# A change to a kernel

A Trainium2 kernel in Tile. Each change is traced through the code before it is run; then its result is given, and at the end why.

## The inputs

From the reference program:

~~~python
D_MODEL = 2048
BATCH = 1
SEQ = 512
DEPTH = 1
PLE_DIM = 256
RMS_EPS = 1e-6
N_HEADS = 16
QK_NOPE_DIM = 128
QK_ROPE_DIM = 64
V_HEAD_DIM = 128
QK_HEAD_DIM = QK_NOPE_DIM + QK_ROPE_DIM
Q_LORA_RANK = 768
KV_LORA_RANK = 512
ROPE_THETA = 10000.0
Q_BLOCK = 128
D_RNN = D_MODEL
RNN_BLOCKS = 16
RNN_BLOCK_DIM = D_RNN // RNN_BLOCKS
CONV_WIDTH = 4
LRU_C = 8.0
PEER_HEADS = 8
N_KEYS = 128
N_EXPERTS = N_KEYS * N_KEYS
PEER_QUERY_DIM = 256
PEER_HALF = PEER_QUERY_DIM // 2
PEER_TOPK = 16
PEER_CHUNK = 128
IN_SPLITS = (Q_LORA_RANK, KV_LORA_RANK, QK_ROPE_DIM, D_RNN, D_RNN, D_MODEL, D_MODEL)
IN_WIDTH = Q_LORA_RANK + KV_LORA_RANK + QK_ROPE_DIM + 2 * D_RNN + 2 * D_MODEL
kernel_name = 'hybrid_mla_rglru_peer_block'
~~~

The reference program's inputs, by name, type and shape:

~~~text
x: float32 [1, 512, 2048]
p: float32 [1, 1, 512, 256]
attn_norm: float32 [1, 2048]
w_in: float32 [1, 2048, 9536]
b_gate: float32 [1, 4096]
q_norm: float32 [1, 768]
w_uq: float32 [1, 768, 3072]
kv_norm: float32 [1, 512]
w_ukv: float32 [1, 512, 4096]
w_attn_o: float32 [1, 2048, 2048]
conv_w: float32 [1, 4, 2048]
conv_b: float32 [1, 2048]
w_rg_a: float32 [1, 16, 128, 128]
b_rg_a: float32 [1, 16, 128]
w_rg_x: float32 [1, 16, 128, 128]
b_rg_x: float32 [1, 16, 128]
lru_lambda: float32 [1, 2048]
w_rnn_o: float32 [1, 2048, 2048]
w_out: float32 [1, 2048, 2048]
ffn_norm: float32 [1, 2048]
w_peer_q: float32 [1, 2048, 2048]
peer_subkeys: float32 [1, 8, 2, 128, 128]
peer_u: float32 [1, 16384, 2048]
peer_v: float32 [1, 16384, 2048]
ple_norm: float32 [1, 2048]
w_ple_gate: float32 [1, 2048, 2048]
w_ple_proj: float32 [1, 256, 2048]
final_norm: float32 [2048]
~~~

## The kernel

This version passes the check below. Parts that the changes do not touch are left out, as marked.

~~~python
from collections import deque
import numpy as np
import concourse.bass as bass
from concourse import mybir
F32 = mybir.dt.float32
F32R = mybir.dt.float32r
I32 = mybir.dt.int32
U32 = mybir.dt.uint32
BF16 = mybir.dt.bfloat16
AF = mybir.ActivationFunctionType
OP = mybir.AluOpType
AX = mybir.AxisListType
PSUM = bass.MemoryType.PSUM
DRAM = bass.MemoryType.DRAM
T = 512
D = 2048
NB = 4
KD = D // 128
# ... lines 19 to 42 stand in the diff
               ("b_rg_a", 16), ("b_rg_x", 16), ("lru_lambda", 16), ("ffn_norm", 16), ("ple_norm", 16),
               ("final_norm", 16)):
    _COLS[_n] = (_off, _k)
    _off += _k
NVEC = _off
def body(tc, A, dbg=None):
    nc = tc.nc
    with (
        tc.tile_pool(name="const", bufs=1) as cp,
        tc.tile_pool(name="gran", bufs=16) as gp,
        tc.tile_pool(name="wts", bufs=2) as wp,
        tc.tile_pool(name="work", bufs=2) as kp,
        tc.tile_pool(name="psum", bufs=2, space=PSUM) as pp,
        tc.tile_pool(name="scratch", bufs=1, space=DRAM) as dp,
        tc.manual_schedule(),
    ):
        Block(tc, A, dbg, cp, gp, wp, kp, pp, dp).run()
class Block:
# ... lines 61 to 67 stand in the diff
        self.later = []
    def gran(self, name, shape=(128, 4, T), dt=F32):
        return self.gp.tile(list(shape), dt, name=name, tag="g8")
    def work(self, name, shape=(128, T), dt=F32):
        return self.kp.tile(list(shape), dt, name=name, tag="w2", bufs=13)
    def small(self, name, shape, dt=F32, bufs=1):
        return self.kp.tile(list(shape), dt, name=name, tag=name, bufs=bufs)
# ... lines 75 to 81 stand in the diff
        if self.dbg is not None and name in self.dbg:
            self.nc.sync.dma_start(self.dbg[name], ap)
    def col(self, name, k):
        return self.vec[:, _COLS[name][0] + k:_COLS[name][0] + k + 1]
    def split(self, hi, lo, src):
        self.nc.scalar.activation(hi, src, AF.Copy)
        self.nc.vector.tensor_tensor(lo, src, hi.bitcast(F32), OP.subtract)
    def split_gain(self, hi, lo, src, g):
        self.nc.scalar.activation(hi, src, AF.Copy, scale=g)
        self.nc.vector.scalar_tensor_tensor(lo, src, g, hi.bitcast(F32), op0=OP.mult, op1=OP.subtract)
# ... lines 92 to 94 left out
    def square_sum(self, acc, src, first, eng=None):
        nc = self.nc
        if first:
            nc.scalar.activation(acc, src, AF.Square)
        else:
            sq = self.work("sq")
            nc.scalar.activation(sq, src, AF.Square)
            (eng or nc.vector).tensor_tensor(acc, acc, sq, OP.add)
    def rstd(self, out, acc, dim, nb=NB):
        nc = self.nc
        ps = self.bank("sm")
        accs = acc if isinstance(acc, list) else [acc]
        for tb in range(nb):
            for i, a in enumerate(accs):
                nc.tensor.matmul(ps[:, tb:tb + 1], a[:, tb * 128:(tb + 1) * 128], self.ones[:, 0:1], start=i == 0,
                                 stop=i == len(accs) - 1)
        v = self.small("rv", (128, NB))[:, :nb]
        nc.vector.tensor_scalar(v, ps[:, 0:nb], 1.0 / dim, EPS, OP.mult, OP.add)
        r = self.small("rr", (128, NB))[:, :nb]
# ... lines 114 to 116 left out
        for tb in range(nb):
            nc.vector.tensor_scalar(dg[:, tb], self.ident, r[:, tb:tb + 1], None, op0=OP.mult)
        yield 1.0
        ps = self.bank("sm")
        for tb in range(nb):
            nc.tensor.matmul(ps[:, tb * 128:(tb + 1) * 128], self.ones, dg[:, tb], start=True, stop=True)
        R = self.work("R", (128, nb * 128))
        nc.scalar.activation(R, ps[:, :nb * 128], AF.Copy)
# ... lines 125 to 140 stand in the diff
                    x[1]()
            self.credit = 0.0
            self.background(4.0)
    def defer(self, quarters, fn):
        self.later.append([quarters, fn])
    def quarter(self, us, rate):
        self.background(us)
        self.steps = self.steps + rate if self.attn else 0.0
        while self.attn and self.steps >= 1.0:
            self.steps -= 1.0
            for h in list(self.attn)[:2]:
# ... lines 152 to 154 left out
                if next(h[1], self) is self:
                    self.attn.remove(h)
        due = [x for x in self.later if x[0] <= 0]
        self.later = [x for x in self.later if x[0] > 0]
        for x in self.later:
# ... lines 160 to 166 left out
    def split_hi(self, un):
# ... lines 168 to 170 left out
        self.nc.scalar.activation(un["hi"], un["raw"], AF.Copy)
    def split_lo(self, un):
        n = un.get("n", 2048)
        c = int(n * un.get("pool", 0.3))
        for eng, x in ((self.nc.gpsimd, slice(0, c)), (self.nc.vector, slice(c, n))):
            if x.stop > x.start:
                eng.tensor_tensor(un["lo"][:, x], un["raw"][:, x], un["hi"][:, x].bitcast(F32), OP.subtract)
    def run_units(self, units):
        nc = self.nc
        n = len(units)
        for u, un in enumerate(units):
            if u > 0 and "post" in units[u - 1]:
                units[u - 1]["post"]()
            if "start" in un:
                un["start"]()
            if u + 2 < n and not un.get("late"):
                self.load(units[u + 2])
            parts = un["mms"](un["hi"], un["lo"])
            for s in range(4):
# ... lines 190 to 196 left out
                if s == 2 and un.get("late"):
                    self.load(units[u + 2])
                if "step" in un:
                    un["step"](s)
                self.quarter(un.get("bg", 6.0) / 4.0, un.get("rate", 1.0))
        if "post" in units[-1]:
            units[-1]["post"]()
    def proj_unit(self, w, src, post, K=KD, n=T, bank="acc", **kw):
        hold = {}
        def mms(hi, lo):
            ps = hold["ps"] = self.bank(bank)
            wk = kcols(hi, lo, K)
            return chunks(mm_list(ps[:, :n], [(wk[k], src(k)) for k in range(K)]))
        return dict(w=w, mms=mms, post=lambda: post(hold["ps"]), **kw)
    def run(self):
        nc, A = self.nc, self.A
        units = self.mixer_units() + self.attention_units()
        units += self.out_units(units) + self.peer_units() + self.ple_units()
        self.vec = self.const("vec", (128, NVEC))
        self.ident = self.const("ident", (128, 128))
        self.ident_r = self.const("ident_r", (128, 128), F32R)
        self.ones = self.const("ones", (128, 128))
        self.mask_b = self.const("mask_b", (128, 128), BF16)
        self.ident_b = self.const("ident_b", (128, 128), BF16)
        self.mhalf = self.const("mhalf", (128, NB))
        self.iota = self.const("iota", (128, 128))
        xg = [self.gran("xg") for _ in range(4)]
        nc.sync.dma_start(self.vec, A["vecs"])
        self.load(units[0])
        for g in range(4):
            nc.sync.dma_start(xg[g], A["xT"][:, 4 * g:4 * g + 4])
        self.load(units[1])
        nc.sync.dma_start(self.ident, A["ident"])
        mtmp = self.work("mtmp", (128, 128))
        nc.sync.dma_start(mtmp, A["mask"])
        nc.sync.dma_start(self.iota, A["iota"])
        nc.vector.memset(self.mhalf, -0.5)
        nc.vector.memset(self.ones, 1.0)
        nc.scalar.activation(self.small("warm", (128, NB)), self.mhalf, AF.Sigmoid)
        self.split_hi(units[0])
        self.split_lo(units[0])
        units[1]["pool"] = 0
        self.zh, self.zl = [], []
        accs = [self.work("ssum"), self.work("ssum")]
        for g in range(4):
            self.zh.append(self.gran("zh", dt=F32R))
            self.zl.append(self.gran("zl", dt=F32R))
            for j in range(4):
                self.split_gain(self.zh[g][:, j], self.zl[g][:, j], xg[g][:, j], self.col("attn_norm", 4 * g + j))
# ... lines 246 to 248 left out
            for x in {0: (0,), 1: (), 2: (1,), 3: (2, 3)}[g]:
                for j in range(4):
                    eng, acc = (nc.gpsimd, accs[0]) if j < 2 else (nc.vector, accs[1])
                    new = x == 0 and j % 2 == 0
                    sq = acc if new else self.work("sq")
                    if j == 0:
                        eng.tensor_tensor(sq, xg[x][:, j], xg[x][:, j], OP.mult)
                    else:
                        nc.scalar.activation(sq, xg[x][:, j], AF.Square)
# ... lines 258 to 263 stand in the diff
        first = units[0].pop("post")
        stats = self.rstd(self.R, accs, D)
        for q in (5, 6, 7):
            self.defer(q, lambda: next(stats))
        self.defer(7, first)
        self.defer(14, lambda: self.bg.append(self.softplus()))
# ... lines 270 to 272 left out
    def zsrc(self, k):
        return self.zh[k // 4][:, k % 4], self.zl[k // 4][:, k % 4]
    def softplus(self):
        nc = self.nc
        lam = self.vec[:, _COLS["lru_lambda"][0]:_COLS["lru_lambda"][0] + 16]
        self.sp8, self.nsp8 = self.const("sp8", (128, 16)), self.const("nsp8", (128, 16))
        e, y, y2, s = (self.small(n, (128, 16)) for n in ("spe", "spy", "spy2", "sps"))
        nc.scalar.activation(e, lam, AF.Abs)
        nc.scalar.activation(e, e, AF.Exp, scale=-1.0)
        nc.vector.tensor_scalar(y, e, 2.0, None, op0=OP.add)
# ... lines 283 to 286 left out
        for c in (15, 13, 11, 9, 7, 5, 3, 1):
            nc.vector.tensor_tensor(s, s, y2, OP.mult)
            nc.vector.tensor_scalar(s, s, 1.0 / c, None, op0=OP.add)
# ... lines 290 to 293 left out
        nc.vector.scalar_tensor_tensor(s, s, 2.0, y2, op0=OP.mult, op1=OP.add)
# ... lines 295 to 297 left out
    def mixer_units(self):
        nc, A = self.nc, self.A
        self.y_d = self.dram("y_d", (4, 128, 4, T))
        self.gates_d = self.dram("gates_d", (32, 128, T))
# ... lines 302 to 308 left out
        lat_units.append(self.proj_unit(A["w_in"][42], self.zsrc, self.kr_post))
        lat_units += [self.lat_unit(0, m, 6, 32, "q_norm", 768) for m in range(6)]
        first = lat_units[0]
        def tables():
            self.rope_g = self.gran("rope_g", (128, 2, T))
            nc.sync.dma_start(self.rope_g[:, 0], A["rope_c"])
            nc.sync.dma_start(self.rope_g[:, 1], A["rope_s"])
            self.lat = [self.gran("lat", dt=F32R) for _ in range(5)]
        first["start"] = tables
        units += lat_units
        units += [self.proj_unit(A["w_in"][43 + m], self.zsrc, self.gate_post(m)) for m in range(32)]
        return units
    def xr_unit(self, grp, g, j):
        nc, A = self.nc, self.A
        m = 4 * g + j
        def post(ps):
            if j == 0:
                grp.update(xc=self.gran("xc"), rg=self.gran("rg"), ig=self.gran("ig"))
# ... lines 327 to 329 left out
            nc.vector.tensor_scalar(x_, xr, self.col("conv_w", 48 + m), self.col("conv_b", m), OP.mult, OP.add)
            for w in (2, 1, 0):
                nc.vector.scalar_tensor_tensor(x_[:, 3 - w:], xr[:, :T - 3 + w], self.col("conv_w", 16 * w + m),
                                               x_[:, 3 - w:], op0=OP.mult, op1=OP.add)
            xh, xl = self.work("th", dt=F32R), self.work("tl", dt=F32R)
            graw = self.work("graw", (128, 256))
            nc.sync.dma_start(graw, A["w_rg"][m])
            self.defer(0, lambda: self.split(xh, xl, x_))
# ... lines 338 to 351 left out
    def yr_unit(self, grp, g, j):
        nc, A = self.nc, self.A
        def post(ps):
# ... lines 355 to 394 left out
    def lat_unit(self, off, m, K, base, gname, dim):
        nc, A = self.nc, self.A
        def post(ps):
# ... lines 398 to 415 left out
    def rope(self, dst_h, dst_l, src):
# ... lines 417 to 420 left out
        def rest():
# ... lines 422 to 433 left out
    def gate_post(self, m):
        nc = self.nc
        def post(ps):
# ... lines 437 to 452 left out
    def unit_a(self, pair, hp):
        nc = self.nc
        hold = {}
        def mms(hi, lo):
# ... lines 457 to 460 left out
        def step(s):
# ... lines 462 to 466 left out
        def post():
            qk = pair["qk0"] = self.gran("qk", (128, 4, T), F32R)
            self.split(qk[:, 0], qk[:, 1], hold["q"])
        return dict(w=self.A["w_uq"][hp][:, :1536], n=1536, mms=mms, post=post, step=step, rate=1.0)
    def unit_b(self, pair, hp):
        hold = {}
        def mms(hi, lo):
# ... lines 474 to 480 left out
            for th in range(2):
                ps = hold["v"][th] = self.bank("acc" if th == 0 else "tr")
                for tb in (2 * th, 2 * th + 1):
                    pairs = []
                    for k in range(4):
                        ch, cl = self.ckv(k)
                        ts = slice(tb * 128, (tb + 1) * 128)
# ... lines 488 to 499 left out
        def step(s):
# ... lines 501 to 507 left out
        def post():
            v_split(1)
            self.attn.append([0, self.attend(pair, hp, 0)])
        return dict(w=self.A["w_ukv"][hp], mms=mms, post=post, step=step, rate=1.5)
    def unit_c(self, pair, hp):
        def post(ps):
# ... lines 514 to 516 left out
    def attend(self, pair, hp, j):
        nc = self.nc
        scale = 192.0 ** -0.5
        qk, qr, vv = pair["qk%d" % j], pair["qr"], pair["vv"]
        hb = slice(64 * j, 64 * j + 64)
        P = []
        pg = self.gran("pg", (128, 2048))
        def scores(i):
# ... lines 525 to 527 left out
            mms = []
# ... lines 529 to 539 left out
            sm = self.small("sme", (128, 1), bufs=4)
            nc.scalar.activation(pt, ps[:, :n], AF.Exp, bias=mx, scale=scale, accum_out=sm)
            P.append((pt, sm))
        def normed(i):
            pt, sm = P[i]
# ... lines 545 to 592 left out
    def out_units(self, before):
        nc, A = self.nc, self.A
# ... lines 595 to 623 left out
        def rnn_unit(m):
# ... lines 625 to 632 left out
            def post(ps):
# ... lines 634 to 637 left out
        def attn_unit(m):
# ... lines 639 to 647 left out
            def post(ps):
# ... lines 649 to 654 left out
        def out_unit(m):
            def start():
# ... lines 657 to 659 left out
                if m == 12:
                    pr = self.gran("pr", (128, 2, T))
                    self.psp = self.gran("psp", (128, 4, T), F32R)
                    nc.sync.dma_start(pr, A["pT"])
                    self.defer(6, lambda: self.split(self.psp[:, 0:2], self.psp[:, 2:4], pr))
            def post(ps):
                d = self.h1[m // 4][:, m % 4]
                nc.vector.tensor_tensor(d, ps, d, OP.add)
# ... lines 668 to 670 left out
                if m % 4 == 3:
                    g = m // 4
                    self.dump("h1_%d" % g, self.h1[g])
                    self.defer(1, lambda: nc.sync.dma_start(self.h1_d[:, 4 * g:4 * g + 4], self.h1[g]))
                if m == 15:
                    self.bg.append(self.rstd(self.R2, hsum[0], D))
                    self.bg.append(self.make_z2())
            return self.proj_unit(A["w_out"][m], lambda k: pair_at(Mh, k), post, start=start)
        def pp_unit(half):
            hold = []
            def mms(hi, lo):
                parts = []
                for j in range(8):
                    w = kcols(hi[:, 256 * j:256 * j + 256], lo[:, 256 * j:256 * j + 256], 2)
                    ps = self.bank("acc") if j % 4 < 3 else self.bank("tr")
# ... lines 686 to 689 left out
            def evac(j):
                t = self.work("pp")
                nc.scalar.activation(t, hold[j], AF.Copy)
                nc.sync.dma_start(self.pp_d[:, 8 * half + j], t)
            def step(s):
                for j in (2 * s, 2 * s + 1):
                    self.defer(0, lambda j=j: evac(j))
            return dict(w=A["w_ple_proj"][half], mms=mms, step=step, bg=12.0)
        before[YS]["start"] = lambda: self.bg.append(y_split())
        return ([rnn_unit(m) for m in range(16)] + [attn_unit(m) for m in range(16)]
                + [out_unit(m) for m in range(16)] + [pp_unit(0), pp_unit(1)])
    def make_z2(self):
        nc = self.nc
        self.z, self.keys = ([], []), []
        def normed(k):
            d = self.h1[k // 4][:, k % 4]
            (nc.gpsimd if k % 2 else nc.vector).tensor_tensor(d, d, self.R2[0], OP.mult)
            if k % 4 == 0:
                self.z[0].append(self.gran("z2h", dt=F32R))
                self.z[1].append(self.gran("z2l", dt=F32R))
            nc.scalar.activation(self.z2(k)[0], d, AF.Copy, scale=self.col("ffn_norm", k))
        def low(k):
            zh, zl = self.z2(k)
            nc.vector.scalar_tensor_tensor(zl, self.h1[k // 4][:, k % 4], self.col("ffn_norm", k), zh.bitcast(F32),
                                           op0=OP.mult, op1=OP.subtract)
        for k in range(KD + 1):
            if k < KD:
# ... lines 717 to 720 left out
        kraw = self.gran("kraw", (128, 2, 8, 128))
        nc.sync.dma_start(kraw, self.A["subkeys"].rearrange("p (h m n) -> p h m n", h=2, m=8))
        for h in range(2):
            kk = self.gran("keys", (128, 8, 2, 128), F32R)
            self.keys.append(kk)
            nc.scalar.activation(kk[:, :, 0], kraw[:, h], AF.Copy)
            for eng, x in ((nc.gpsimd, slice(0, 3)), (nc.vector, slice(3, 8))):
                eng.tensor_tensor(kk[:, x, 1], kraw[:, h, x], kk[:, x, 0].bitcast(F32), OP.subtract)
            yield 1.3
    def z2(self, k, lo=0):
        return self.z[0][k // 4][:, k % 4, lo:], self.z[1][k // 4][:, k % 4, lo:]
    def peer_units(self):
        nc, A = self.nc, self.A
        self.S = []
        units = [self.q_unit(m) for m in range(16)]
        ng = 128 // EG
        nl = E0 // EG
# ... lines 738 to 749 stand in the diff
            if s >= 2:
                self.w_tile(self.nxt[0][s - 2], s - 2)
        lag[2]["start"] = begin_bg
        lag[-1]["step"] = first_gated
        units += lag
        for g in range(ng):
            if g >= nl:
# ... lines 757 to 759 left out
    def top16(self, rows):
        nc = self.nc
        n = rows[0][0].shape[1]
        c = len(rows) * (0.08 + n / 960.0)
        alts = [self.work("alt", (128, 256))[:, :n] for _ in rows]
        for v, ov, oi in rows:
            nc.vector.max(ov[:, 0:8], v)
        for v, ov, oi in rows:
            nc.vector.max_index(oi[:, 0:8], ov[:, 0:8], v)
        yield 2 * c
        for alt, (v, ov, oi) in zip(alts, rows):
            nc.vector.match_replace(alt, ov[:, 0:8], v, -3.0e38)
        for alt, (v, ov, oi) in zip(alts, rows):
            nc.vector.max(ov[:, 8:16], alt)
        yield 2 * c
        for alt, (v, ov, oi) in zip(alts, rows):
            nc.vector.max_index(oi[:, 8:16], ov[:, 8:16], alt)
        yield c
    def route(self, m):
        nc = self.nc
        if m == 0:
            rt = self.gran("rt", (128, 2048))
# ... lines 782 to 786 left out
        for tbs in ((0, 1), (2, 3)):
            yield from self.top16([(self.S[m // 4][:, m % 4, tb * 128:(tb + 1) * 128], tops[:, tb, m], topi[:, tb, m])
                                   for tb in tbs])
            if m % 2:
                rows = []
                for tb in tbs:
                    cand = self.work("cand", (128, 16, 16))
                    nc.vector.tensor_tensor(cand, tops[:, tb, m - 1].unsqueeze(2).to_broadcast([128, 16, 16]),
                                            tops[:, tb, m].unsqueeze(1).to_broadcast([128, 16, 16]), OP.add)
                    rows.append((cand.rearrange("p a b -> p (a b)"), self.best[:, tb, m // 2], self.bidx[:, tb, m // 2]))
                yield 0.7
                yield from self.top16(rows)
    def q_unit(self, m):
        nc = self.nc
        def post(ps):
            qh, ql = self.work("th", dt=F32R), self.work("tl", dt=F32R)
            self.split(qh, ql, ps)
            self.defer(1, lambda: scores(qh, ql))
        def scores(qh, ql):
            if m % 4 == 0:
                self.S.append(self.gran("S"))
            kk = self.keys[m // 8][:, m % 8]
            for h in range(2):
                ps = self.bank("tr").rearrange("p (t n) -> p t n", t=2)
                for i in range(2):
                    ts = slice((2 * h + i) * 128, (2 * h + i + 1) * 128)
                    nc.tensor.matmul(ps[:, i], qh[:, ts], kk.rearrange("p c n -> p (c n)"), start=True, stop=False)
                    nc.tensor.matmul(ps[:, i, :128], ql[:, ts], kk[:, 0], start=False, stop=True)
                sc = self.S[-1][:, m % 4, h * 256:(h + 1) * 256].rearrange("p (t n) -> p t n", t=2)
                nc.scalar.activation(sc, ps[:, :, :128], AF.Copy)
# ... lines 817 to 837 stand in the diff
        nc.vector.tensor_scalar(half[:, 1], b2, 15, None, op0=OP.bitwise_and)
        halff = self.work("halff", (128, 2, 128))
        nc.vector.tensor_copy(halff, half)
        topf = self.work("topf", (128, 8, 2, 16))
        nc.vector.tensor_copy(topf.rearrange("p h c k -> p (h c k)"), self.topi[:, tb].rearrange("p m k -> p (m k)"))
        ei = self.work("ei", (128, 2, 8, 16))
        yield 1.0
        for c in range(2):
            eq = self.gran("eq", (128, 8, 16, 16))
            nc.vector.tensor_tensor(
                eq.rearrange("p h s k -> p (h s) k"),
                halff[:, c].unsqueeze(2).to_broadcast([128, 128, 16]),
                self.iota[:, 0:16].unsqueeze(1).to_broadcast([128, 128, 16]), OP.is_equal)
            yield 2.2
            nc.vector.tensor_tensor(eq, eq, topf[:, :, c].unsqueeze(2).to_broadcast([128, 8, 16, 16]), OP.mult)
            yield 2.2
# ... lines 854 to 860 stand in the diff
        nc.scalar.activation(gt, gt, AF.Exp)
        yield 1.5
        gs = self.small("gs", (128, 8))
        nc.vector.tensor_reduce(gs, gt, AX.X, OP.add)
# ... lines 865 to 895 stand in the diff
    def gate_matrix(self):
# ... lines 897 to 908 stand in the diff
                nc.vector.tensor_tensor(part[:, c], hot[:, 1], over(self.slotg[0][:, c]), OP.mult)
            nc.vector.tensor_tensor(hot[:, 1], hot[:, 1], over(self.slotg[1][:, 0]), OP.mult)
            return hot[:, 0], (part[:, 0], part[:, 1], hot[:, 1])
        wait = deque()
        stage = []
        for b in range(TD // 4 + 2):
            if b < TD // 4:
                wait.append(hots(4 * b))
            if b >= 2:
                at, bt = wait.popleft()
                t0 = 4 * (b - 2)
# ... lines 920 to 938 stand in the diff
                                     sg.rearrange("p (g e) t -> p g (e t)", e=EG))
            if q == 0 and tc_ == TD // TG - 1:
                self.defer(3, first)
        def first():
            self.fetch_gates(0, range(EG))
            self.fetch_acts(0)
# ... lines 945 to 1000 stand in the diff
        if k == 0:
            self.sums.append(self.work("ssum"))
        if k % 4 == 0:
            self.eh.append(self.gran("eh", dt=F32R))
            self.el.append(self.gran("el", dt=F32R))
        d = self.h2[k // 4][:, k % 4]
        self.split_gain(self.eh[-1][:, k % 4], self.el[-1][:, k % 4], d, self.col("ple_norm", k))
        self.square_sum(self.sums[0], d, k == 0, eng=nc.gpsimd)
    def yacc(self, d):
        if not self.accs:
            self.accs = [self.gran("yacc", (128, 5, TD)) for _ in range(3)] + [self.work("yacc15", (128, 1, TD))]
        return self.accs[d // 5][:, d % 5]
    def w_tile(self, t, e):
        hi, lo = self.work("wh", (128, TD), F32R), self.work("wl", (128, TD), F32R)
        self.split(hi, lo, t)
        self.wcur[e] = (hi, lo)
    def u_unit(self, i2):
        nc = self.nc
        hold = {}
        lag = i2 < E0
        def start():
            if not lag:
                gt = hold["gt"] = self.work("gtile", (128, TD))
                nc.sync.dma_start(gt.rearrange("p (c t) -> p c t", t=TG), self.g_d[i2 // EG, :, :, i2 % EG])
            if i2 == 128 - EG + 1:
                self.drain()
                for q in range(4):
                    self.h2.append(self.gran("h2"))
# ... lines 1029 to 1043 stand in the diff
            self.nc.sync.dma_start(gt.rearrange("p (c t) -> p c t", t=TG), self.g_d[g, :, :, e])
            self.nxt[g, e] = gt
    def fetch_acts(self, g):
        ta = self.gran("acts", (128, EG, TD))
        self.nc.sync.dma_start(ta, self.a_d[g])
        self.nxt[g] = [ta[:, e] for e in range(EG)]
    def gate(self, t, gt):
        self.nc.vector.tensor_tensor(t, t, gt, OP.mult)
    def gate_lagging(self, g):
        for e in range(EG):
            self.gate(self.nxt[g][e], self.nxt.pop((g, e)))
    def v_unit(self, g, c):
        nc = self.nc
        hold = {}
# ... lines 1058 to 1064 stand in the diff
            for d, e in order:
                vs = slice(e * 512 + d * 128, e * 512 + (d + 1) * 128)
                wh, wl = self.wcur[e]
                out += [[hold["ps"][d][:, :TD], a, b, False, False]
                        for a, b in ((hi[:, vs], wh), (hi[:, vs], wl), (lo[:, vs], wh))]
                out[-3][3] = e == 0
                out[-1][4] = e == EG - 1
            return chunks(out)
        def add(d):
            k = 4 * c + d
            if g == last:
                self.last_add(k, hold["ps"][d][:, :TD])
                return
            y = self.yacc(k)
            if g == 0:
                nc.scalar.activation(y, hold["ps"][d][:, :TD], AF.Copy)
            else:
                nc.vector.tensor_tensor(y, hold["ps"][d][:, :TD], y, OP.add)
        def step(s):
            if s > 0:
                add(s - 1)
            if g == last and 4 * c + s >= 2:
                self.residual(4 * c + s - 2)
            if g + 1 < nl:
                if s == 2 and c in (0, 1):
                    self.fetch_gates(g + 1, (2 * c, 2 * c + 1))
# ... lines 1091 to 1102 stand in the diff
                self.nxt.pop(g)
            if g + 1 < nl:
                if c == 1:
                    self.fetch_acts(g + 1)
                if c == 3:
                    self.gate_lagging(g + 1)
            if g == last and c == 0:
                self.drain()
        def post():
            add(3)
# ... lines 1113 to 1120 stand in the diff
        def e_unit(half, m):
            hold = {}
            ts = slice(half * HT, (half + 1) * HT)
            def start():
                hold["pp"] = self.work("ppt", (128, HT))
                nc.sync.dma_start(hold["pp"], self.pp_d[:, m, ts])
                if half == 0 and m == 0:
                    self.defer(2, lambda: self.bg.append(self.rstd(self.Rp, self.sums[0], D)))
            def post(ps):
# ... lines 1130 to 1132 left out
                nc.vector.tensor_tensor(t, ps[:, :HT], self.Rp[0][:, ts], OP.mult)
                if half and m == 15:
                    rest(t)
                else:
                    self.defer(0, lambda: rest(t))
            def rest(t):
                nc.scalar.activation(t, t, AF.Sigmoid)
                nc.vector.tensor_tensor(t, hold["pp"], t, OP.mult)
                d = self.h2[m // 4][:, m % 4, ts]
                nc.vector.tensor_tensor(d, d, t, OP.add)
# ... lines 1143 to 1147 left out
                if not new:
                    nc.vector.tensor_tensor(self.fsum[half][-1], self.fsum[half][-1], sq, OP.add)
                if half == 0 and m == 15:
                    self.defer(1, lambda: self.bg.append(self.final(0)))
            return self.proj_unit(self.A["w_ple_gate"][m],
                                  lambda k: (self.eh[k // 4][:, k % 4, ts], self.el[k // 4][:, k % 4, ts]), post,
                                  n=HT, start=start, bg=BG_E) | {"n": 2048}
        return [e_unit(half, m) for half in range(2) for m in range(16)]
    def final(self, half):
        nc = self.nc
        ts = slice(half * HT, (half + 1) * HT)
        R = []
        yield from self.rstd(R, self.fsum[half], D, HT // 128)
        for k in range(KD):
            d = self.h2[k // 4][:, k % 4, ts]
            gcol = self.col("final_norm", k)
            if k % 4 == 3:
                nc.scalar.activation(d, d, AF.Copy, scale=gcol)
# ... lines 1166 to 1168 left out
            if k % 2:
                eng = nc.scalar if half and k % 4 == 1 else nc.sync
                out = lambda eng=eng, k=k: eng.dma_start(self.A["out"][:, k - 1:k + 1, ts],
                                                         self.h2[k // 4][:, k % 4 - 1:k % 4 + 1, ts])
                if half:
                    out()
                else:
                    self.defer(3, out)
# ... lines 1177 to 1189 left out
def _cols_to_tiles(w, order):
    K = w.shape[0] // 128
# ... lines 1192 to 1268 left out
~~~

## The check

Each version is built for the chip and then run in the instruction-level simulator with its race detector on. The run must end, and the outputs must be finite and agree with the reference within bounds. A version can fail by a data race, a semaphore race, a deadlock, NaN or inf, wrong values, a read of memory that it has not written, or a refusal by the build. The simulator fills memory that was never written with NaN and refuses most reads of bytes that still belong to an earlier tile. Tile gives a tile its slot at its first write; tiles of one tag take their slots in the order in which the code first writes them, while other ready work may be reordered; a deadlock over slots is found when the kernel is built.

## Change 1, to the kernel above

~~~diff
--- before.py
+++ after.py
@@ -19,24 +19,26 @@
 H = 16
 EPS = 1e-6
 NEG = -1.0e30
-TD = 384
+EX = 32
+NR = 128 // EX
+T0 = 128 + EX
+TD = T - T0
 EG = 4
-E0 = 48
-TG = 128
-NI = 16
-GS = 8
-POOL = 0.375
+E0 = 64
+TG = 32
+NI = 64
+GS = 32
 ST = 2
 YS = -1
 LT = 3
 HT = 256
 NROW = 3
 BG_Q = 8.5
-BG_LAG = 7.5
+BG_LAG = 5.4
 BG_E = 1.2
-BG_U = 3.4
-BG_V = 3.3
-BG_V0 = (1.6, 3.0, 3.0, 0.0)
+BG_U = (5.8, 3.6)
+BG_V = (4.8, 2.8)
+BG_V0 = (2.0, 3.4, 3.4, 0.6)
 _COLS = {}
 _off = 0
 for _n, _k in (("attn_norm", 16), ("b_gate", 32), ("q_norm", 6), ("kv_norm", 4), ("conv_w", 64), ("conv_b", 16),
@@ -61,7 +63,10 @@
     def __init__(self, tc, A, dbg, cp, gp, wp, kp, pp, dp):
         self.tc, self.nc, self.A, self.dbg = tc, tc.nc, A, dbg
         self.cp, self.gp, self.wp, self.kp, self.pp, self.dp = cp, gp, wp, kp, pp, dp
+        self.big = pp.tile([128, 4 * T], F32, name="big", tag="big", bufs=1)
+        self.nacc = 0
         self.bg = deque()
+        self.late = deque()
         self.credit = 0.0
         self.attn = deque()
         self.steps = 0.0
@@ -75,7 +80,13 @@
     def const(self, name, shape, dt=F32):
         return self.cp.tile(list(shape), dt, name=name)
     def bank(self, name):
-        return self.pp.tile([128, T], F32, name=name, tag=name, bufs={"acc": 3, "sc": 2, "tr": 2, "sm": 1}[name])
+        if name in ("sc", "tr"):
+            return self.pp.tile([128, T], F32, name=name, tag=name, bufs=2)
+        i = 3
+        if name == "acc":
+            i = self.nacc % 3
+            self.nacc += 1
+        return self.big[:, i * T:(i + 1) * T]
     def dram(self, name, shape):
         return self.dp.tile(list(shape), F32, name=name)
     def dump(self, name, ap):
@@ -125,16 +136,17 @@
         out.append(R)
         yield 1.0
     def background(self, us):
-        self.credit = min(self.credit + us, 4.0) if self.bg else 0.0
-        while self.bg and self.credit > 0.0:
+        self.credit = min(self.credit + us, 4.0) if self.bg or self.late else 0.0
+        while (self.bg or self.late) and self.credit > 0.0:
+            queue = self.bg or self.late
             try:
-                self.credit -= next(self.bg[0])
+                self.credit -= next(queue[0])
             except StopIteration:
-                self.bg.popleft()
+                queue.popleft()
     def drain(self, flush=True):
         if self.dbg is not None:
             print("drain", [getattr(b, "__name__", b) for b in self.bg], len(self.later))
-        while self.bg or (flush and self.later):
+        while self.bg or self.late or (flush and self.later):
             if flush:
                 due, self.later = self.later, []
                 for x in due:
@@ -258,6 +270,10 @@
                     if not new:
                         eng.tensor_tensor(acc, acc, sq, OP.add)
         nc.vector.tensor_copy(self.ident_r, self.ident)
+        self.sel = self.const("sel", (128, EX))
+        nc.vector.tensor_tensor(self.sel, self.ident[:, :EX], self.ident[:, EX:2 * EX], OP.add)
+        for q in range(2, NR):
+            nc.vector.tensor_tensor(self.sel, self.sel, self.ident[:, q * EX:(q + 1) * EX], OP.add)
         nc.vector.tensor_copy(self.mask_b, mtmp)
         nc.vector.tensor_copy(self.ident_b, self.ident)
         self.R = []
@@ -738,12 +754,14 @@
         self.g_d = self.dram("g_d", (ng, 128, TD // TG, EG, TG))
         self.a_d = self.dram("a_d", (nl, 128, EG, TD))
         self.wcur, self.nxt, self.accs, self.sums = {}, {}, [], []
-        self.h2, self.eh, self.el, self.av, self.xn, self.slotT = [], [], [], [], [], []
+        self.h2, self.eh, self.el, self.ix, self.gat = [], [], [], [], []
+        self.nrow = NROW
         lag = [self.u_unit(i2) for i2 in range(E0)]
         def begin_bg():
             for tb in range(NB):
                 self.bg.append(self.lookup(tb))
             self.bg.append(self.gate_matrix())
+            self.late.append(self.gathered())
         def first_gated(s):
             if s == 1:
                 self.gate_lagging(0)
@@ -817,21 +835,28 @@
                 nc.vector.tensor_tensor(sc, ps[:, :, 128:], sc, OP.add)
             self.defer(0, lambda: self.bg.append(self.route(m)))
         return self.proj_unit(self.A["w_peer_q"][m], self.z2, post, bg=BG_Q, pool=1 if m > 1 else 0.4)
-    def make_xn(self):
-        nc = self.nc
-        self.xn.append(self.gran("xn", (128, D)))
-        for q in range(4):
-            ps = self.bank("sm")
-            for j in range(4):
-                zh, zl = self.z2(4 * q + j)
-                nc.tensor.matmul(ps[:, j * 128:(j + 1) * 128], zh[:, :128], self.ident_r, start=True, stop=False)
-                nc.tensor.matmul(ps[:, j * 128:(j + 1) * 128], zl[:, :128], self.ident_r, start=False, stop=True)
-            nc.scalar.activation(self.xn[0][:, q * 512:(q + 1) * 512], ps, AF.Copy)
-            yield 0.5
+    def make_xn(self, b):
+        def turn(g, zs):
+            for k in range(4 * g, 4 * g + 4):
+                for i, z in enumerate(zs):
+                    self.nc.tensor.matmul(self.big[:, k * 128:(k + 1) * 128], z[:, k % 4], self.ident_r, start=i == 0,
+                                          stop=i == 1)
+        for g in range(4):
+            zs = [z[g][:, :, :128] for z in self.z]
+            if b:
+                for i, z in enumerate(self.z):
+                    zs[i] = self.work("zx", dt=F32R).rearrange("p (j q t) -> p j q t", j=4, q=NR)
+                    self.nc.scalar.activation(zs[i], z[g][:, :, 128:T0].unsqueeze(2).to_broadcast([128, 4, NR, EX]),
+                                              AF.Copy)
+                zs = [z.rearrange("p j q t -> p j (q t)") for z in zs]
+            yield from self.soon(lambda: turn(g, zs))
+    def soon(self, fn):
+        done = []
+        self.defer(2, lambda: done.append(fn()))
+        while not done:
+            yield 1.0
     def lookup(self, tb):
         nc = self.nc
-        if tb == 0:
-            self.ix0, self.gat0 = self.small("ix0", (128, 128), I32), self.small("gat0", (128, 128))
         half = self.work("half", (128, 2, 128), U32)
         b2 = self.bidx[:, tb].rearrange("p h s -> p (h s)")
         nc.vector.tensor_scalar(half[:, 0], b2, 4, None, op0=OP.logical_shift_right)
@@ -854,7 +879,7 @@
             nc.vector.tensor_reduce(ei[:, c], eq, AX.X, OP.add)
             yield 2.2
         e2 = ei.rearrange("p c h s -> p c (h s)")
-        gf = self.gat0 if tb == 0 else self.work("gt", (128, 128))
+        gf = self.small("gat0", (128, 128)) if tb == 0 else self.work("gt", (128, 128))
         gt = gf.rearrange("p (h s) -> p h s", h=8)
         best = self.best[:, tb]
         nc.vector.tensor_tensor(gt, best, best[:, :, 0:1].to_broadcast([128, 8, 16]), OP.subtract)
@@ -865,31 +890,39 @@
         nc.vector.reciprocal(gs, gs)
         nc.vector.tensor_tensor(gt, gt, gs.unsqueeze(2).to_broadcast([128, 8, 16]), OP.mult)
         yield 0.6
+        if tb < 2:
+            ef, ix = self.work("ef", (128, 128)), self.small("ix%d" % tb, (128, 128), I32)
+            nc.vector.scalar_tensor_tensor(ef, e2[:, 0], 128.0, e2[:, 1], op0=OP.mult, op1=OP.add)
+            nc.vector.tensor_copy(ix, ef)
+            yield 0.4
         if tb == 0:
-            ef = self.work("ef", (128, 128))
-            nc.vector.scalar_tensor_tensor(ef, e2[:, 0], 128.0, e2[:, 1], op0=OP.mult, op1=OP.add)
-            nc.vector.tensor_copy(self.ix0, ef)
-            self.dump("idx0", self.ix0)
-            self.dump("gat0", gf)
-            yield 0.4
-        else:
-            if tb == 1:
-                self.nslot = 0
-                self.slotT = self.work("sloti", (128, 2, TD), BF16)
-                self.slotg = [self.work("slotg", (128, 2, TD), BF16), self.work("slotg3", (128, 1, TD), BF16)]
-            self.defer(LT, lambda: self.slot_major(tb, e2, gf))
-            yield 1.1
+            self.ix.append(ix)
+            self.gat.append(gf)
+            return
+        if tb == 1:
+            n = 128 // NR
+            self.ix.append(self.small("ixe", (128, n), I32))
+            self.gat.append(self.small("gate", (128, n)))
+            for q in range(NR):
+                for dst, src in ((self.ix[1], ix), (self.gat[1], gf)):
+                    nc.sync.dma_start(dst[q * EX:(q + 1) * EX], src[:EX, q * n:(q + 1) * n])
+            self.nslot = 0
+            self.slotT = self.work("sloti", (128, 2, TD), BF16)
+            self.slotg = [self.work("slotg", (128, 2, TD), BF16), self.work("slotg3", (128, 1, TD), BF16)]
+        self.defer(LT, lambda: self.slot_major(tb, e2, gf))
+        yield 1.1
     def slot_major(self, tb, e2, gf):
         nc = self.nc
-        ps = self.bank("sm")
+        ps = self.bank("sc")
         for c, src in enumerate((e2[:, 0], e2[:, 1], gf)):
             nc.tensor.transpose(ps[:, c * 128:(c + 1) * 128], src, self.ident)
-        ts = slice((tb - 1) * 128, tb * 128)
-        nc.scalar.activation(self.slotT[:, :, ts], ps[:, :256].rearrange("p (c t) -> p c t", c=2), AF.Copy)
+        ps = ps[:, :384].rearrange("p (c t) -> p c t", c=3)[:, :, max(0, T0 - tb * 128):]
+        ts = slice(max(0, tb * 128 - T0), (tb + 1) * 128 - T0)
+        nc.scalar.activation(self.slotT[:, :, ts], ps[:, :2], AF.Copy)
         g1, g2, g3 = self.slotg[0][:, 0, ts], self.slotg[0][:, 1, ts], self.slotg[1][:, 0, ts]
-        rest = self.work("rest", (128, 128))
-        nc.scalar.activation(g1, ps[:, 256:384], AF.Copy)
-        nc.vector.tensor_tensor(rest, ps[:, 256:384], g1, OP.subtract)
+        rest = self.work("rest", (128, ts.stop - ts.start))
+        nc.scalar.activation(g1, ps[:, 2], AF.Copy)
+        nc.vector.tensor_tensor(rest, ps[:, 2], g1, OP.subtract)
         nc.vector.tensor_copy(g2, rest)
         nc.vector.tensor_tensor(g3, rest, g2, OP.subtract)
         self.nslot = tb
@@ -897,12 +930,14 @@
         nc = self.nc
         while self.nslot < NB - 1:
             yield 1.0
-        iota = self.work("iota_b", (128, 128, 4), BF16)
-        nc.vector.tensor_copy(iota, self.iota.unsqueeze(2).to_broadcast([128, 128, 4]))
+        iota = self.work("iota_b", (128, 128, 2), BF16)
+        nc.vector.tensor_copy(iota, self.iota.unsqueeze(2).to_broadcast([128, 128, 2]))
+        shape = [128, 2, 128, 2]
+        iota = iota.unsqueeze(1).to_broadcast(shape)
         def hots(t0):
             def over(x):
-                return x[:, t0:t0 + 4].unsqueeze(1).to_broadcast([128, 128, 4])
-            hot, part = self.work("hot", (128, 2, 128, 4), BF16), self.work("part", (128, 2, 128, 4), BF16)
+                return x[:, t0:t0 + 4].rearrange("p (a b) -> p a b", b=2).unsqueeze(2).to_broadcast(shape)
+            hot, part = self.work("hot", (128, 2, 2, 128, 2), BF16), self.work("part", (128, 2, 2, 128, 2), BF16)
             for c in range(2):
                 nc.vector.tensor_tensor(hot[:, c], iota, over(self.slotT[:, c]), OP.is_equal)
             for c in range(2):
@@ -920,19 +955,18 @@
                 tc_, ti = t0 // TG, t0 % TG
                 if ti == 0:
                     stage = [self.gran("stage", (128, NI, TG)) for _ in range(128 // NI)]
-                ps = self.bank("acc").rearrange("p (k n) -> p k n", k=4)
+                ps = self.bank("sc").rearrange("p (k n) -> p k n", k=4)
                 for k in range(4):
                     for i, b_ in enumerate(bt):
-                        nc.tensor.matmul(ps[:, k], at[:, :, k], b_[:, :, k], start=i == 0, stop=i == 2)
+                        nc.tensor.matmul(ps[:, k], at[:, k // 2, :, k % 2], b_[:, k // 2, :, k % 2], start=i == 0,
+                                         stop=i == 2)
                 for q, sg in enumerate(stage):
                     nc.scalar.activation(sg.rearrange("p i t -> p t i")[:, ti:ti + 4],
                                          ps[:, :, q * NI:(q + 1) * NI], AF.Copy)
                 if ti == TG - 4:
                     for q, sg in enumerate(stage):
                         self.defer(ST * q, self.store_gates(q, sg, tc_))
-                    if tc_ < TD // TG - 1:
-                        yield 32.0
-            yield 1.7
+            yield 2.15
     def store_gates(self, q, sg, tc_):
         def run():
             self.nc.scalar.dma_start(self.g_d[q * NI // EG:(q + 1) * NI // EG, :, tc_].rearrange("g p e t -> p g (e t)"),
@@ -945,56 +979,66 @@
         return run
     def gathered(self):
         nc = self.nc
-        self.av.append(self.gran("av", (128, D)))
-        av, xn = self.av[0], self.xn[0]
-        dots, act, steps, rows = {}, {}, [], {}
-        for g in range(128 // GS + 1):
-            if g < 128 // GS:
-                steps += [("u", s) for s in range(g * GS, (g + 1) * GS)]
-            if g > 0:
-                steps += [("v", s) for s in range((g - 1) * GS, g * GS)]
-        n = 0
-        for m, (kind, s) in enumerate(steps):
+        ns = (128, 128 // NR)
+        steps = [(kind, b, s) for kind, b in (("u", 0), ("u", 1), ("v", 1), ("v", 0)) for s in range(ns[b])]
+        dots = [self.small("dots%d" % b, (128, ns[b])) for b in range(2)]
+        act = [self.small("act%d" % b, (128, ns[b])) for b in range(2)]
+        rows, n = {}, 0
+        for m, (kind, b, s) in enumerate(steps):
             while n < len(steps) and n - m < self.nrow:
+                k_, b_, s_ = steps[n]
                 rows[n] = self.gran("row", (128, D))
-                nc.gpsimd.indirect_dma_start(out=rows[n], out_offset=None, in_=self.A["peer_" + steps[n][0]],
-                                             in_offset=bass.IndirectOffsetOnAxis(
-                                                 ap=self.ix0[:, steps[n][1]:steps[n][1] + 1], axis=0))
+                nc.gpsimd.indirect_dma_start(out=rows[n], out_offset=None, in_=self.A["peer_" + k_],
+                                             in_offset=bass.IndirectOffsetOnAxis(ap=self.ix[b_][:, s_:s_ + 1], axis=0))
                 n += 1
+            if kind == "u" and s == 0:
+                yield from self.make_xn(b)
             r = rows.pop(m)
-            g, i = s // GS, s % GS
             if kind == "u":
-                if i == 0:
-                    dots[g] = self.small("dots", (128, GS), bufs=2)
-                nc.vector.tensor_tensor_reduce(out=r, in0=r, in1=xn, op0=OP.mult, op1=OP.add, scale=1.0, scalar=0.0,
-                                               accum_out=dots[g][:, i:i + 1])
-                if i == GS - 1:
-                    act[g] = self.small("act", (128, GS), bufs=3)
-                    nc.scalar.activation(act[g], dots[g], AF.Gelu_apprx_tanh)
+                nc.vector.tensor_tensor_reduce(out=r, in0=r, in1=self.big, op0=OP.mult, op1=OP.add, scale=1.0,
+                                               scalar=0.0, accum_out=dots[b][:, s:s + 1])
+                if s % GS == GS - 1:
+                    x = slice(s + 1 - GS, s + 1)
+                    nc.scalar.activation(act[b][:, x], dots[b][:, x], AF.Gelu_apprx_tanh)
+                    nc.vector.tensor_tensor(act[b][:, x], act[b][:, x], self.gat[b][:, x], OP.mult)
+            elif s == 0:
+                nc.vector.tensor_scalar(self.big, r, act[b][:, 0:1], None, op0=OP.mult)
             else:
-                if i == 0:
-                    nc.vector.tensor_tensor(act[g], act[g], self.gat0[:, g * GS:(g + 1) * GS], OP.mult)
-                if s == 0:
-                    nc.vector.tensor_scalar(av, r, act[g][:, i:i + 1], None, op0=OP.mult)
+                nc.vector.scalar_tensor_tensor(self.big, r, act[b][:, s:s + 1], self.big, op0=OP.mult, op1=OP.add)
+            if kind == "v" and s == ns[b] - 1:
+                av = self.gran("av", (128, D))
+                for q in range(4):
+                    nc.scalar.activation(av[:, q * T:(q + 1) * T], self.big[:, q * T:(q + 1) * T], AF.Copy)
+                if b == 0:
+                    self.av = av
                 else:
-                    nc.vector.scalar_tensor_tensor(av, r, act[g][:, i:i + 1], av, op0=OP.mult, op1=OP.add)
-            yield 2.25
+                    yield from self.soon(lambda: self.fold(av))
+            yield 2.35
+    def fold(self, av):
+        nc = self.nc
+        ps = self.big[:, :KD * EX]
+        for k in range(KD):
+            nc.tensor.matmul(ps[:, k * EX:(k + 1) * EX], av[:, k * 128:(k + 1) * 128], self.sel, start=True, stop=True)
+        self.ave = self.small("ave", (128, KD, EX))
+        nc.scalar.activation(self.ave, ps.rearrange("p (k t) -> p k t", t=EX), AF.Copy)
     def residual0(self):
         nc = self.nc
         for q in range(4):
             ps = self.bank("sm")
             for j in range(4):
                 k = 4 * q + j
-                nc.tensor.transpose(ps[:, j * 128:(j + 1) * 128], self.av[0][:, k * 128:(k + 1) * 128], self.ident)
+                nc.tensor.transpose(ps[:, j * 128:(j + 1) * 128], self.av[:, k * 128:(k + 1) * 128], self.ident)
             d = self.h2[q][:, :, :128]
             nc.vector.tensor_tensor(d, ps.rearrange("p (j t) -> p j t", j=4), d, OP.add)
-            yield 0.6
+            d = self.h2[q][:, :, 128:T0]
+            nc.vector.tensor_tensor(d, self.ave[:, 4 * q:4 * q + 4], d, OP.add)
+            yield 0.8
             for j in range(4):
-                d = self.h2[q][:, j, 128:]
+                d = self.h2[q][:, j, T0:]
                 nc.vector.tensor_tensor(d, self.yacc(4 * q + j), d, OP.add)
                 yield 0.5
     def last_add(self, k, ps):
-        d = self.h2[k // 4][:, k % 4, 128:]
+        d = self.h2[k // 4][:, k % 4, T0:]
         self.nc.vector.tensor_tensor(d, ps, d, OP.add)
     def residual(self, k):
         nc = self.nc
@@ -1029,15 +1073,17 @@
                     nc.sync.dma_start(self.h2[q], self.h1_d[:, 4 * q:4 * q + 4])
                 self.bg.append(self.residual0())
         def post(ps):
-            t = self.work("ga", (128, TD))
-            nc.scalar.activation(t, ps[:, :TD], AF.Gelu_apprx_tanh)
             if lag:
+                t = self.work("ga", (128, TD))
+                nc.scalar.activation(t, ps[:, :TD], AF.Gelu_apprx_tanh)
                 nc.scalar.dma_start(self.a_d[i2 // EG, :, i2 % EG], t)
             else:
+                t = ps[:, :TD]
+                nc.scalar.activation(t, t, AF.Gelu_apprx_tanh)
                 self.gate(t, hold["gt"])
                 self.w_tile(t, i2 % EG)
-        return self.proj_unit(self.A["u_t"][i2], lambda k: self.z2(k, 128), post, n=TD, bank="tr", start=start,
-                              bg=BG_LAG if lag else BG_U, pool=1 if lag else POOL) | {"n": 2048}
+        return self.proj_unit(self.A["u_t"][i2], lambda k: self.z2(k, T0), post, n=TD, bank="tr", start=start,
+                              bg=BG_LAG if lag else BG_U[i2 % 2 == 0], pool=0 if lag else i2 % 2) | {"n": 2048}
     def fetch_gates(self, g, es):
         for e in es:
             gt = self.work("gtile", (128, TD))
@@ -1058,7 +1104,7 @@
         nl, last = E0 // EG, 128 // EG - 1
         def mms(hi, lo):
             out = []
-            hold["ps"] = [self.bank("acc" if d < 3 else "sc") for d in range(4)]
+            hold["ps"] = [self.bank("sc" if d < 2 else "tr") for d in range(4)]
             order = [(d, e) for d in range(4) for e in range(EG)]
             if c == 0:
                 order = [(d, e) for e in range(EG) for d in range(2)] + order[8:]
@@ -1091,12 +1137,6 @@
                 if s >= 2 and c == 3:
                     self.w_tile(self.nxt[g + 1][s - 2], s - 2)
         def start():
-            if g == 0 and c == 0:
-                self.nrow = NROW - 1
-                self.bg.append(self.make_xn())
-                self.bg.append(self.gathered())
-            if g == nl:
-                self.nrow = NROW
             if g < nl and c == 0:
                 for e in (2, 3):
                     self.w_tile(self.nxt[g][e], e)
@@ -1113,8 +1153,8 @@
             if g == last and c == 3:
                 for k in (14, 15):
                     self.residual(k)
-        return dict(w=self.A["v_t"][g, c], mms=mms, post=post, step=step, start=start, bg=BG_V0[c] if g < nl else BG_V,
-                    pool=POOL)
+        return dict(w=self.A["v_t"][g, c], mms=mms, post=post, step=step, start=start,
+                    bg=BG_V0[c] if g < nl else BG_V[c % 2], pool=c % 2 == 0)
     def ple_units(self):
         nc = self.nc
         self.Rp, self.fsum = [], ([], [])
~~~

### Trace

1. The diff in order:
- Constants: EX=32, NR=4, T0=160, TD=352, E0=64, TG=32, NI=64, GS=32, and new background budgets.
- `__init__`: one PSUM tile `big` [128, 2048] and the queue `late`.
- `bank`: "acc" and "sm" become slices of `big`; "sc" and "tr" keep 2 buffers each.
- `background` and `drain` also serve `late`.
- `run`: const `sel` (128, 32).
- `peer_units`: lists `ix`, `gat`, and `gathered` placed on `late`.
- `make_xn`, `soon`: transposes into `big`, with `zx` work tiles.
- `lookup`: smalls `ix0`, `ix1`, `ixe`, `gate`, and SBUF to SBUF DMAs.
- `slot_major`, `gate_matrix`: bank "sc", new slices, `iota_b`, `hot` and `part` shapes.
- `gathered`, `fold`: smalls `dots0/1`, `act0/1`, `ave`; gran `row`, `av`.
- `residual0`, `last_add`, `u_unit`, `v_unit`: T0 slices, in-place PSUM gelu, banks "sc"/"tr".

2. PSUM space. `big` is 2048 x 4 = 8192 B, or 4 banks; sc 2 and tr 2 bring the sum to 8. The Trainium skill's PSUM page gives 8 banks of 2 KiB, so this fits exactly.

3. Does another user of `big` run while `gathered` holds it? `gathered` starts only when `bg` is empty, so after `gate_matrix`. From there u units use "tr", v units "sc" and "tr". `residual0` takes "sm" only after `self.drain()` at i2 = 125, and that loop now runs while `late` is non-empty. `e_unit` takes "acc" later still. No overlap remains here.

4. Rotation of "acc" by `self.nacc % 3`. The longest printed hold is unit 0: `self.defer(7, first)` reads slice 0 about quarter 7 or 8, while slice 0 is next written by unit 3 at quarter 12. `pp_unit` writes j=4 into the slice of j=0 in step 2, after `evac(0)` deferred at step 0. Most other attention users of "acc" stand in left-out lines and are not guessed at.

5. `gate_matrix` shapes. `TD // 4` = 88, so b runs 0 to 89. TD // TG = 11 exactly. `hot` is 2x2x128x2 bf16 = 2048 B, the work slot size. For k = 0..3, `at[:, k // 2, :, k % 2]` picks token t0 + 2a + b = t0 + k. The stage is 64 x 32 x 4 = 8192 B. Store q=0 covers g 0..15, and `first` fetches g=0 four quarters later. These agree.

6. `slot_major`. tb=1: source columns 32: (96 wide), `ts` = 0:96. tb=2: 96:224. tb=3: 224:352. `rest` has the same width. All 352 columns are written before `nslot` reaches 3.

7. Is the gate matrix done before `gate_lagging(0)` in unit 63? The printed yields give about 17 per lookup, so near 70, and 90 x 2.15 = 193.5, plus a remainder of routing and slot waits, about 290 in all. The supply is near 63 x 5.4 = 340. It ends around unit 55, and `gathered` starts after that. Sc tiles of `gate_matrix` therefore do not meet those of the v units.

8. Extra tokens. `ixe` partition q*32+t gets slots 32q..32q+31 of token 128+t, and `zx` replicates the same 32 columns four times in the same q,t order. `sel` has a one where p mod 32 = t. `fold` yields [d, t] in `big[:, :512]`, copied into `ave` before the b=0 v steps overwrite `big`, because `soon` holds the generator. In `make_xn` every pair starts and stops before the next clears bits in its bank, so each sum is complete. The TTR has one PSUM input, which the skill's PSUM page allows.

9. Slots. Gran in the gated phase: z2 8, yacc 3, rows 3, av 1 = 15 of 16; after the drain z2 8, yacc 3, av 1, h2 4 = 16. Work: `make_xn(1)` comes after 128 u steps at 2.35, about 300. Supply before the gated part is about 40 + 16 x 9.4 = 190, so it falls near g = 19. There wcur 8, yacc15 1, gtile 1, zx 2 = 12 of 13. In the lag phase the 13 are full (8 + 4 gtile + 1), but zx is not there.

10. SBUF growth. Do the new small tiles fit? Per partition, padded to 32 B:
- gran 16 x 8192 = 131072; work 13 x 2048 = 26624.
- wts: `raw`, `hi`, `lo` of 2048 fp32 each, pool `bufs=2`: 6 x 8192 = 49152. Their tile calls are left out, but `self.load(units[u + 2])` runs while unit u+1 waits unsplit, `hi` and `lo` are both read by the running unit while the next is split, and both meet F32R operands.
- Subtotal 206848.
- const: vec 234 columns = 936, padded 960; ident, ident_r, ones, iota 2048; mask_b, ident_b 512; mhalf 32; sp8, nsp8 128. Sum 3680.
- small before: rv, rr 64; warm 32; softplus 256; sme 128; ix0 and gat0 1024; gs 32; dots 64; act 96. Sum 1696.
- The old total is 212224 plus a few left-out smalls.

11. The limit. The Trainium skill's SBUF page gives 224 KiB active less 16 KiB for descriptor scratch, about 208 KiB = 212992 B. The old version leaves 768 B, consistent with its passing.

12. The new total. Removed: old dots and act, 160. Added: sel 128, ix1 512, ixe 128, gate 128, dots0 512, dots1 128, act0 512, act1 128, ave 16 x 32 x 4 = 2048; sum 4224. Result: 212224 - 160 + 4224 = 216288 B, 3296 B above 212992. `xn` and the old `av` were gran slots, and gran keeps 16 buffers, so their removal frees nothing. `big` is PSUM. No printed hunk shrinks a pool.

13. Remaining places. `u_unit` post: `t = ps[:, :TD]`, gelu in place as fp32, gate with one PSUM input, then `split`; it ends before the next `mms`. `residual0` writes 0:128, 128:160 and 160:, covering all columns.

14. Weighing. Dataflow, banks and slots hold in the printed lines; the riskiest access of that kind is DVE reading `big` while `make_xn(1)` must rewrite it, ordered by the tracked dependency on one tile. The space total comes first, since the build meets it before any run and it holds on every schedule. It rests on the inferred six weight buffers and on the approximate 208 KiB. The forecast is a refusal for lack of SBUF space, with real doubt left by those two figures.

Verdict before the run: the build refuses it (chance of passing: 40 in 100).

### Result

The version was refused by the build.

~~~text
ValueError: Not enough space for pool "work" with 31.625 kb per partition, max_allocated=0 in MemoryType.SB. There was 28.125 kb per partition left
  Pool allocated at kernel.py:56
  line 1305, in kernel: body(tc, aps)
  line 53, in body: tc.tile_pool(name="const", bufs=1) as cp,
~~~

## Trying a fix

Step 12 found it: the message's "work" pool asks 31.625 kb with 28.125 kb left, so 3584 B must go; step 12 estimated 3296 B. The new `small` tiles, `ave` foremost, are the excess. Idle `work` slots and `gat` can hold their contents.

~~~diff
--- before.py
+++ after.py
@@ -892,5 +892,6 @@
         yield 0.6
         if tb < 2:
-            ef, ix = self.work("ef", (128, 128)), self.small("ix%d" % tb, (128, 128), I32)
+            ef = self.work("ef", (128, 128))
+            ix = self.small("ix0", (128, 128), I32) if tb == 0 else self.work("ix1", (128, 128), I32)
             nc.vector.scalar_tensor_tensor(ef, e2[:, 0], 128.0, e2[:, 1], op0=OP.mult, op1=OP.add)
             nc.vector.tensor_copy(ix, ef)
@@ -982,6 +983,4 @@
         ns = (128, 128 // NR)
         steps = [(kind, b, s) for kind, b in (("u", 0), ("u", 1), ("v", 1), ("v", 0)) for s in range(ns[b])]
-        dots = [self.small("dots%d" % b, (128, ns[b])) for b in range(2)]
-        act = [self.small("act%d" % b, (128, ns[b])) for b in range(2)]
         rows, n = {}, 0
         for m, (kind, b, s) in enumerate(steps):
@@ -996,14 +995,17 @@
             r = rows.pop(m)
             if kind == "u":
+                i = s % GS
+                if i == 0:
+                    dots = self.small("dots", (128, GS))
                 nc.vector.tensor_tensor_reduce(out=r, in0=r, in1=self.big, op0=OP.mult, op1=OP.add, scale=1.0,
-                                               scalar=0.0, accum_out=dots[b][:, s:s + 1])
+                                               scalar=0.0, accum_out=dots[:, i:i + 1])
                 if s % GS == GS - 1:
                     x = slice(s + 1 - GS, s + 1)
-                    nc.scalar.activation(act[b][:, x], dots[b][:, x], AF.Gelu_apprx_tanh)
-                    nc.vector.tensor_tensor(act[b][:, x], act[b][:, x], self.gat[b][:, x], OP.mult)
+                    nc.scalar.activation(dots, dots, AF.Gelu_apprx_tanh)
+                    nc.vector.tensor_tensor(self.gat[b][:, x], dots, self.gat[b][:, x], OP.mult)
             elif s == 0:
-                nc.vector.tensor_scalar(self.big, r, act[b][:, 0:1], None, op0=OP.mult)
+                nc.vector.tensor_scalar(self.big, r, self.gat[b][:, 0:1], None, op0=OP.mult)
             else:
-                nc.vector.scalar_tensor_tensor(self.big, r, act[b][:, s:s + 1], self.big, op0=OP.mult, op1=OP.add)
+                nc.vector.scalar_tensor_tensor(self.big, r, self.gat[b][:, s:s + 1], self.big, op0=OP.mult, op1=OP.add)
             if kind == "v" and s == ns[b] - 1:
                 av = self.gran("av", (128, D))
@@ -1020,5 +1022,5 @@
         for k in range(KD):
             nc.tensor.matmul(ps[:, k * EX:(k + 1) * EX], av[:, k * 128:(k + 1) * 128], self.sel, start=True, stop=True)
-        self.ave = self.small("ave", (128, KD, EX))
+        self.ave = self.work("ave", (128, KD, EX))
         nc.scalar.activation(self.ave, ps.rearrange("p (k t) -> p k t", t=EX), AF.Copy)
     def residual0(self):
~~~

Moving `ave` frees 2048 B and `ix1` 512 B; replacing `dots0`, `dots1`, `act0` and `act1` with one 128 B `dots` frees 1152 B. That is 3712 B against 3584 B. A new risk is one `work` slot held from `fold` to `residual0`: eight `wcur`, `yacc15`, `gtile` and `ave` make 11 of 13, with `zx` already released. A slot or race fault that the build refusal hid remains possible. Chance of passing: 77 in 100.

The patched version passed the check.

The run confirms that the 3712 B freed are enough for the build and that the slots still suffice in the check; the patched version was not run on a chip. The patch cures the fault and keeps every part of the change. It gives up one of the 13 work slots from `fold` to `residual0`, and one for `ix1` from its writing in `lookup(1)` until the copies out of it are done. No hunk was tested alone, and the count of 11 held slots was not measured.

## Why change 1 failed

The deciding rule is the build's: the pools' standing bytes per partition must fit together. The Trainium skill's SBUF page gives the size, about 208 KiB usable. Each `small` name has a tag of its own and so keeps its slots throughout. Before the change nothing but spare space protected these lines: net growth is 4064 B, so the earlier kernel had 480 B left.

On a chip. The build refuses this version, so no program exists and nothing reaches a chip.

The trace in hindsight. The forecast was right, and steps 10 to 12 decided it by the real cause. The growth, 4224 - 160 = 4064 B, recounts exactly.

Two results of the sum are off. Step 11, "The old version leaves 768 B": it left 4064 - 3584 = 480 B. Step 12, "3296 B above 212992": the message gives 3584 B. The gap is 288 B. Of it, 128 B is in "work" (5760 B of small tiles against 5632 B counted), which step 10 had allowed for as "a few left-out smalls".

Step 10 rested on left-out lines for the six weight buffers. The message supports them: about 212,800 B less 28800 B leaves about 184,000 B for the other pools, against 184032 B counted. The bank and slot findings of steps 3 to 9 could not be tested by the failing build; the patched version's pass agrees with them.

To carry over. When a change adds tiles with tags of their own to a nearly full SBUF, add up every pool in bytes per partition. Count no saving for a buffer taken out of a shared tag whose slot count and slot size stay the same.
